# A change to a kernel

A Trainium2 kernel in Tile. Each change is traced through the code before it is run; then its result is given, and at the end why.

## The inputs

From the reference program:

~~~python
D_MODEL = 1024
BATCH = 1
SEQ = 512
DEPTH = 2
DEC_BATCH = 1
DEC_SEQ = 512
PAST_LEN = 128
HEAD_DIM = 64
GRID_W = 64
NA_HEADS = 4
NA_WIN_H = 8
NA_WIN_W = 16
SW_HEADS = 4
SW_KV_HEADS = 2
SW_HALF_WINDOW = 128
SW_BLOCK = 128
DIL_PAIRS = ((128, 1), (512, 4), (2048, 16))
DIL_HEADS_PER_GROUP = 2
DIL_HEADS = DIL_HEADS_PER_GROUP * len(DIL_PAIRS)
DIFF_HEADS = 4
DIFF_HALF = HEAD_DIM // 2
DIFF_Q_BLOCK = 128
T5_BUCKETS = 32
T5_MAX_DIST = 128
T5_B0 = 0
T5_C0 = T5_B0 + SW_HEADS
T5_D0 = T5_C0 + DIL_HEADS
T5_HEADS = T5_D0 + DIFF_HEADS
A_W = 3 * NA_HEADS * HEAD_DIM
B_W = (SW_HEADS + 2 * SW_KV_HEADS) * HEAD_DIM
C_W = 3 * DIL_HEADS * HEAD_DIM
D_W = 3 * DIFF_HEADS * HEAD_DIM
PROJ_WIDTH = A_W + B_W + C_W + D_W
SPLIT_POINTS = (A_W, A_W + B_W, A_W + B_W + C_W)
MIX_WIDTH = (NA_HEADS + SW_HEADS + DIL_HEADS + DIFF_HEADS) * HEAD_DIM
D_FF = 2816
RMS_EPS = 1e-6
NEG_INF = -1e30
kernel_name = 'hybrid_parallel_heads_bidir_encoder'
_drawn_inputs = setup_inputs
def setup_inputs(seed: int = 0) -> dict:
    key = jax.random.key(seed)
    ks = jax.random.split(key, 24)
    D = D_MODEL
    def nrm(k, shape, scale):
        return jax.random.normal(k, shape, jnp.float32) * scale
    return {
        'x_prompt': nrm(ks[0], (BATCH, SEQ, D), 1.0),
        'x_sample': nrm(ks[1], (DEC_BATCH, DEC_SEQ, D), 1.0),
        'c_prompt': nrm(ks[2], (BATCH, D), 1.0),
        'c_sample': nrm(ks[3], (DEC_BATCH, D), 1.0),
        'norm_attn_g': 1.0 + nrm(ks[4], (DEPTH, D), 0.05),
        'norm_ffn_g': 1.0 + nrm(ks[5], (DEPTH, D), 0.05),
        'w_ada': nrm(ks[6], (DEPTH, D, 6 * D), 0.5 * D ** -0.5),
        'b_ada': nrm(ks[7], (DEPTH, 6 * D), 0.02),
        'w_in': nrm(ks[8], (DEPTH, D, PROJ_WIDTH), D ** -0.5),
        'qkn_a': 1.0 + nrm(ks[9], (DEPTH, 2, HEAD_DIM), 0.05),
        'qkn_b': 1.0 + nrm(ks[10], (DEPTH, 2, HEAD_DIM), 0.05),
        'qkn_c': 1.0 + nrm(ks[11], (DEPTH, 2, HEAD_DIM), 0.05),
        'qkn_d': 1.0 + nrm(ks[12], (DEPTH, 2, DIFF_HALF), 0.05),
        'rpb_a': nrm(ks[13], (DEPTH, NA_HEADS, 2 * NA_WIN_H - 1, 2 * NA_WIN_W - 1), 0.1),
        'sink_b': nrm(ks[14], (DEPTH, SW_HEADS), 0.5),
        't5_table': nrm(ks[15], (T5_BUCKETS, T5_HEADS), 0.1),
        'lam_d': nrm(ks[16], (DEPTH, 4, DIFF_HALF), 0.1),
        'subln_d': 1.0 + nrm(ks[17], (DEPTH, HEAD_DIM), 0.05),
        'w_out': nrm(ks[18], (DEPTH, MIX_WIDTH, D), MIX_WIDTH ** -0.5),
        'w_up': nrm(ks[19], (DEPTH, D, 2 * D_FF), D ** -0.5),
        'conv_w': nrm(ks[20], (DEPTH, 3, 2 * D_FF), 0.3) + jnp.array([0.0, 1.0, 0.0], jnp.float32)[None, :, None],
        'conv_b': nrm(ks[21], (DEPTH, 2 * D_FF), 0.02),
        'w_down': nrm(ks[22], (DEPTH, D_FF, D), D_FF ** -0.5),
    }
def setup_inputs(seed=0):
    import zlib
    import numpy as np
    out = dict(_drawn_inputs(seed))
    spreads = {}
    factors = {'norm_attn_g': 8.0,
     'qkn_a': 8.0,
     'qkn_b': 8.0,
     'qkn_c': 8.0,
     'qkn_d': 8.0,
     'rpb_a': 8.0,
     'sink_b': 8.0,
     't5_table': 8.0,
     'lam_d': 8.0,
     'subln_d': 7.085,
     'conv_b': 6.144}
    for name, (base, spread) in spreads.items():
        noise = np.random.default_rng([zlib.crc32(name.encode()), seed]).standard_normal(out[name].shape)
        drawn = base * np.exp(spread * noise) if base else spread * noise
        out[name] = __import__('jax').numpy.asarray(drawn.astype(out[name].dtype))
    for name, factor in factors.items():
        out[name] = (out[name] * factor).astype(out[name].dtype)
    return out
~~~

## The kernel

This version passes the check below. Parts that the changes do not touch are left out, as marked.

~~~python
import math
from contextlib import ExitStack
import concourse.bass as bass
import concourse.tile as tile
from concourse import mybir
F32 = mybir.dt.float32
F32R = mybir.dt.float32r
I32 = mybir.dt.int32
AF = mybir.ActivationFunctionType
ALU = mybir.AluOpType
PSUM = bass.MemoryType.PSUM
DRAM = bass.MemoryType.DRAM
DEPTH = 2
D = 1024
T = 512
NG = 2
KC = D // 128
# ... lines 18 to 21 left out
UNITS = ["D0", "C0", "D1", "C1", "A0", "C2", "A1", "B0", "B1"]
CHUNK = {"A0": 0, "A1": 1, "B0": 2, "B1": 3, "C0": 4, "C1": 5, "C2": 6, "D0": 7, "D1": 8}
# ... lines 24 to 47 left out
def trunk_kernel(tc, xT, cT, w_ada, b_ada, norm_g, w_in, w_out, w_out9, w_up, w_down, conv, qkn, rpb,
                 amask, t5, onehot, tmask, sink, lam_d, subln, blk, ident_in, out):
    nc = tc.nc
    with ExitStack() as ctx:
        const = ctx.enter_context(tc.tile_pool(name="const", bufs=1))
        hp = ctx.enter_context(tc.tile_pool(name="hp", bufs=16))
        psum = ctx.enter_context(tc.tile_pool(name="psum", bufs=1, space=PSUM))
        dram = ctx.enter_context(tc.tile_pool(name="dram", bufs=1, space=DRAM))
        dma = nc.sync.dma_start
# ... lines 57 to 60 left out
        p_pp = lambda: ps("pp", 1)
# ... lines 62 to 64 left out
        ident = const.tile([128, 128], F32, name="ident")
# ... lines 66 to 71 left out
        snk = const.tile([128, DEPTH, 4], F32, name="snk")
        nsnk = const.tile([128, DEPTH, 4], F32, name="nsnk")
        sub_t = const.tile([128, DEPTH], F32, name="sub_t")
        lamv = const.tile([128, DEPTH, 2], F32, name="lamv")
# ... lines 76 to 78 left out
        def rsqrt(pool, src, n, inv):
            v = pool.tile([128, n], F32, name="rs_v", tag="rs_v", bufs=2)
            i1 = pool.tile([128, n], I32, name="rs_i", tag="rs_i", bufs=2)
            y = pool.tile([128, n], F32, name="rs_y", tag="rs_y", bufs=3)
            t = pool.tile([128, n], F32, name="rs_t", tag="rs_t", bufs=2)
            nc.vector.tensor_scalar(v, src, inv, EPS, op0=ALU.mult, op1=ALU.add)
            nc.vector.tensor_scalar(i1, v.bitcast(I32), 1, None, op0=ALU.logical_shift_right)
            nc.vector.tensor_scalar(y.bitcast(I32), i1, -1.0, 1597463007.0, op0=ALU.mult, op1=ALU.add)
            for _ in range(3):
                nc.vector.tensor_tensor(t, y, y, op=ALU.mult)
                nc.vector.scalar_tensor_tensor(t, t, -0.5, v, op0=ALU.mult, op1=ALU.mult)
                nc.vector.scalar_tensor_tensor(y, t, 1.5, y, op0=ALU.add, op1=ALU.mult)
            return y
        class Weights:
# ... lines 93 to 97 left out
            def split(self, s, cols):
                hi = self.pool.tile([128, self.width], F32R, name="whi", tag="whi", bufs=self.ring)
                lo = self.pool.tile([128, self.width], F32R, name="wlo", tag="wlo", bufs=self.ring)
# ... lines 101 to 111 left out
        def ada(W, pool, l, c6, tag=("ft", 5), bank=None):
            n = W.width // 512
            for half in range(2):
# ... lines 115 to 126 left out
                pt = p_pp()
                for d in range(4):
                    nc.tensor.transpose(pt[:, 4 * d:4 * d + 4], row[:2 * NG, d * 128:(d + 1) * 128], ident[:4, :4])
                t = pool.tile([128, 4, 4], F32, name="at4", tag="at4", bufs=1)
                nc.vector.tensor_copy(t.rearrange("p a b -> p (a b)"), pt[:, :16])
                m = mod[:, l, c6, 4 * half:4 * half + 4]
                nc.vector.tensor_tensor(m, t[:, :, 0:2], t[:, :, 2:4], op=ALU.add)
                nc.vector.tensor_tensor(
                    m, m, bada[:, l, c6 * 8 + 4 * half:c6 * 8 + 4 * half + 4, None].to_broadcast([128, 4, 2]),
                    op=ALU.add)
            if c6 in (1, 4):
                j = c6 // 3
                nc.vector.scalar_tensor_tensor(
                    ab[:, l, j], mod[:, l, c6], 1.0,
                    ng[:, l, j, :, None].to_broadcast([128, 8, 2]), op0=ALU.add, op1=ALU.mult)
        def square(pool, acc, x, first):
            if first:
                nc.scalar.activation(acc, x, AF.Square)
            else:
                sq = pool.tile([128, T], F32, name="n_sq", tag="ft")
                nc.scalar.activation(sq, x, AF.Square)
                nc.vector.tensor_tensor(acc, acc, sq, op=ALU.add)
        def norm_rstd(acc):
            pt = p_tp()
            for i in range(4):
                nc.tensor.matmul(pt[:, i:i + 1], acc[:, i * 128:(i + 1) * 128], ones, start=(i == 0),
                                 stop=True, skip_group_check=True)
            return rsqrt(const, pt[:, :4], 4, 1.0 / D)
        def norm_rows(r):
            pb = p_tp()
            for i in range(4):
                nc.tensor.transpose(pb[:, i * 128:(i + 1) * 128], r[:, i:i + 1].to_broadcast([128, 128]), ident)
            return pb
        def norm_scale(acc):
            return norm_rows(norm_rstd(acc))
        def norm_apply(pool, xg, pb, l, j, g):
            hs = []
            for k in range(KC):
                t = pool.tile([128, T], F32, name="n_t", tag="ft")
                nc.vector.scalar_tensor_tensor(t, xg[:, k], ab[:, l, j, k, g:g + 1], pb, op0=ALU.mult,
                                               op1=ALU.mult)
                hi = hp.tile([128, T], F32R, name="hh", tag="hh")
                lo = hp.tile([128, T], F32R, name="hl", tag="hl")
                sh = mod[:, l, 3 * j, k, g:g + 1]
                nc.scalar.activation(hi, t, AF.Identity, bias=sh)
                nc.vector.scalar_tensor_tensor(lo, t, sh, hi.bitcast(F32), op0=ALU.add, op1=ALU.subtract)
                hs.append((hi, lo))
# ... lines 174 to 180 stand in the diff
        tv = dram.tile([14, 1280], F32, name="tv")
        at_ctx = ExitStack()
        W = attention_weights(0)
        with tc.tile_pool(name="px0", bufs=5, reuse_waits="tile") as px:
            cs = px.tile([128, KC, NG], F32, name="cs", bufs=1)
            dma(cs, cT)
            dma2(ident, ident_in)
# ... lines 188 to 196 left out
            nc.scalar.activation(e, cs, AF.Exp, scale=-1.0)
            nc.vector.tensor_scalar(e, e, 1.0, None, op0=ALU.add)
            nc.vector.reciprocal(e, e)
            nc.vector.tensor_tensor(cs, cs, e, op=ALU.mult)
            nc.scalar.activation(csr[:, :, :NG], cs, AF.Copy)
# ... lines 202 to 211 left out
            hs = [norm_apply(px, xs[g], pbs[g], 0, 0, g) for g in range(NG)]
            for c6 in range(2, 6):
                ada(WA, px, 0, c6, bank=p_sc)
            for t_, src in ((blk_t, blk), (qg, qkn), (sub_t, subln)):
                dma2(t_, src)
            dma2(snk.rearrange("p a b -> p (a b)"),
# ... lines 218 to 227 left out
            for a, b in ((0, 512), (512, 1024), (1024, 1280)):
                pt = p_tp()
                nc.tensor.matmul(pt[:14, :b - a], t5_t, oh[:, a:b], start=True, stop=True)
                nc.vector.scalar_tensor_tensor(tm[:, a:b], pt[:14, :b - a], -1.0, tm[:, a:b], op0=ALU.mult,
                                               op1=ALU.add)
# ... lines 233 to 251 left out
            for m, i in MIXER.items():
                nc.vector.tensor_scalar(qg[:, :, i, 0], qg[:, :, i, 0], -GSCALE[m], None, op0=ALU.mult)
            nc.vector.tensor_scalar(nsnk, snk, -1.0, None, op0=ALU.mult)
            lt = px.tile([128, 32], F32, name="lt", bufs=1)
            for l in range(DEPTH):
                li = 0.8 - 0.6 * math.exp(-0.3 * l)
                ls = px.tile([128, 2], F32, name=f"ls{l}", bufs=1)
                for i in range(2):
                    nc.vector.scalar_tensor_tensor(lt, lam_t[:, l, 2 * i], 1.0, lam_t[:, l, 2 * i + 1],
                                                   op0=ALU.mult, op1=ALU.mult, accum_out=ls[:, i:i + 1])
                nc.scalar.activation(ls, ls, AF.Exp)
                nc.vector.memset(lamv[:, l, 0:1], 1.0)
                nc.vector.tensor_tensor(lamv[:, l, 1:2], ls[:, 1:2], ls[:, 0:1], op=ALU.subtract)
                nc.vector.tensor_scalar(lamv[:, l, 1:2], lamv[:, l, 1:2], -li, None, op0=ALU.add)
                nc.vector.tensor_scalar(sub_t[:, l:l + 1], sub_t[:, l:l + 1], 1.0 - li, None, op0=ALU.mult)
        for l in range(DEPTH):
            m_sp, x_sp0 = m_sps[l], x_sp0s[l]
            if l:
# ... lines 270 to 276 stand in the diff
                    return ap.tile([128, T], F32, name=name, tag="misc", bufs=2)
                def small(n, name, bufs=2):
# ... lines 279 to 285 stand in the diff
                        dma(b[:, :w], skew_read(t5s[h], w + 126, 127, w))
                        return b
                    w = m_tile("awin")
                    dma(b, amask)
                    dma(w[:, :489], skew_read(rps[l, 2 * n + i], 945, 456, 489))
                    wv = w[:, :504].rearrange("p (r x) -> p r x", x=63)[:, :, :48]
# ... lines 292 to 297 left out
                def bias_of(u, b, qb):
                    m, n = u[0], int(u[1])
                    if m == "D":
                        return b[:, 384 - 128 * qb:896 - 128 * qb]
                    if m == "A":
                        return (b[:, 0:256], b[:, 256:640], b[:, 256:640], b[:, 640:896])[qb]
                    if m == "C" and n > 0:
                        return b[:, :128]
                    return b[:, 128 if qb == 0 else 0:256 if qb == 3 else 384]
                cstat = {}
                def project(st):
                    u, g, wt = st.u, st.g, st.wt
# ... lines 310 to 316 stand in the diff
                    strided = u in ("C1", "C2")
                    vin = u[0] != "A"
                    per = 768 // Wd
                    for i in range(4):
                        if i:
                            yield
                        p = p_mm()
                        w_ = Wd if vin else nq
                        for k in range(KC):
                            wh, wl = (x[:, (k % per) * Wd:(k % per) * Wd + w_] for x in wt[k // per])
                            hh, hl = ((x[:, i:T:4] if strided else x[:, i * 128:(i + 1) * 128])
                                      for x in hs[g][k])
                            mm3(p[:, :w_], (hh, hl), (wh, wl), k == 0, k == KC - 1)
                        nc.scalar.activation(raw[:, i, :nq], p[:, :nq], AF.Copy)
                        if vin:
                            pv = p[:, nq:Wd].rearrange("p (h d) -> p h d", d=64)
                            nc.scalar.activation(V[:, i, :nh, 0], pv, AF.Copy)
                            nc.vector.tensor_tensor(V[:, i, :nh, 1], pv, V[:, i, :nh, 0].bitcast(F32),
                                                    op=ALU.subtract)
                    if not vin:
                        yield
                        p = p_mm()
                        for k in range(KC):
                            wh, wl = (x[:, (k % per) * Wd + nq:(k % per) * Wd + Wd] for x in wt[k // per])
                            mm3(p, (wh, wl), hs[g][k], k == 0, k == KC - 1)
                        yield
                        vT = m_tile("vT")
                        nc.scalar.activation(vT.rearrange("p (j r c) -> p j r c", j=4, r=8),
                                             p.rearrange("p (r j c) -> p j r c", r=8, j=4), AF.Copy)
                        pt = p_pp()
                        for i in range(4):
                            nc.tensor.transpose(pt[:, i * 128:(i + 1) * 128], vT[:, i * 128:(i + 1) * 128], ident)
                        pv = pt.rearrange("p (i h d) -> p i h d", i=4, h=2)
                        nc.scalar.activation(V[:, :, :, 0], pv, AF.Copy)
                        for h in range(2):
                            nc.vector.tensor_tensor(V[:, :, h, 1], pv[:, :, h], V[:, :, h, 0].bitcast(F32),
                                                    op=ALU.subtract)
                def prepare(st):
                    u, raw, nq = st.u, st.raw, st.nq
                    mi = MIXER[u[0]]
                    hd = 32 if u[0] == "D" else 64
# ... lines 358 to 364 stand in the diff
                                                sq[:, :2 * nq].rearrange("p (h d) -> p h d", d=hd),
                                                axis=mybir.AxisListType.X, op=ALU.add)
                    yield
                    r = rsqrt(ap, ss, 4 * n, 1.0 / hd)
                    for i in range(0, 4, 2):
                        rv = raw[:, i:i + 2, :nq].rearrange("p i (h d) -> p i h d", d=hd)
# ... lines 371 to 384 stand in the diff
                        pt = p_pp()
                        for i in range(4):
                            if u[0] == "A":
                                o = pt.rearrange("p (j r c) -> p r j c", j=4, r=8)[:nch, 2 * i:2 * i + 2]
                            else:
                                o = pt[:nch, i * 128:(i + 1) * 128]
                            nc.tensor.transpose(o, raw[:, i, j * 128:j * 128 + nch], ident)
                        g_ = qg[:nch, l, mi, j:j + 1]
                        hi = ap.tile([128, T], F32R, name="pr_h", tag="pr_h", bufs=2)
                        lo = ap.tile([128, T], F32R, name="pr_l", tag="pr_l", bufs=2)
                        nc.scalar.activation(hi[:nch], pt[:nch], AF.Copy, scale=g_)
# ... lines 396 to 411 stand in the diff
                    nc.scalar.activation(hi[:, :n], pt[:, :n], AF.Copy)
                    nc.vector.tensor_tensor(lo[:, :n], pt[:, :n], hi[:, :n].bitcast(F32), op=ALU.subtract)
                    return hi, lo
                def softmax(s, p, b, n, mn, den, init):
                    nc.vector.tensor_tensor_reduce(s[:, :n], p, b, 1.0, init, op0=ALU.add, op1=ALU.min,
                                                   accum_out=mn)
# ... lines 418 to 424 stand in the diff
                                                o.rearrange("p (j r c) -> p j r c", r=8, j=4)[b:b + 64],
                                                t.rearrange("p (j r c) -> p j r c", r=8, j=4)[b:b + 64], op=ALU.add)
                    else:
                        nc.vector.tensor_tensor(mx[b:b + 64], o[b:b + 64], t[b:b + 64], op=ALU.add)
                def band_scores(st, s):
# ... lines 430 to 436 stand in the diff
                        sd = s_tile()
                        pd = p_sc()
                    for qb in range(4):
                        if qb:
                            yield
                        lo, hi = (qb, qb + 1) if diag else (max(qb - 1, 0), min(qb + 2, 4))
                        n = (hi - lo) * 128
                        if diag:
                            p = pd[:, lo * 128:hi * 128]
                            sv = sd[:, lo * 128:hi * 128]
                        else:
                            p = p_sc()[:, :n]
                            sv = s_tile()
                        qq = q[:, qb * 128:(qb + 1) * 128]
                        nc.tensor.matmul(p, qq, kh[:, lo * 128:hi * 128], start=True, stop=False)
                        nc.tensor.matmul(p, qq, kl[:, lo * 128:hi * 128], start=False, stop=True)
# ... lines 453 to 467 stand in the diff
                    o = p_ov()
                    if u in ("C1", "C2"):
                        yield
                        pt = p_tp()
                        for c in range(4):
                            nc.tensor.transpose(pt[:, c * 128:(c + 1) * 128], S[c][0], ident)
                        ph, pl = split_pt(pt, T)
                        for c in range(4):
                            sl = slice(c * 128, (c + 1) * 128)
                            vv = st.V[:, c, vh].rearrange("p a d -> p (a d)")
                            nc.tensor.matmul(o[:, sl], vv, ph[:, sl], start=True, stop=False)
                            nc.tensor.matmul(o[:, sl], vv, pl[:, sl], start=False, stop=True)
                    else:
                        for kb in range(4):
                            if kb:
                                yield
                            q0, q1 = max(kb - 1, 0), min(kb + 2, 4)
                            pt = p_tp()
                            for qb in range(q0, q1):
                                sv, lo = S[qb]
                                nc.tensor.transpose(pt[:, (qb - q0) * 128:(qb - q0 + 1) * 128],
                                                    sv[:, (kb - lo) * 128:(kb - lo + 1) * 128], ident)
                            n = (q1 - q0) * 128
                            ph, pl = split_pt(pt, n)
                            vv = st.V[:, kb, vh].rearrange("p a d -> p (a d)")
                            sl = slice(q0 * 128, q1 * 128)
                            nc.tensor.matmul(o[:, sl], vv, ph[:, :n], start=(kb == 0), stop=False,
                                             skip_group_check=True)
                            nc.tensor.matmul(o[:, sl], vv, pl[:, :n], start=False, stop=(kb == 3),
                                             skip_group_check=True)
                    put_head(u, o, s, st.mx)
                def diff_scores(st, s, qp):
                    A = st.A[s, qp] = []
# ... lines 501 to 507 stand in the diff
                            q, k_ = st.q[2 * s + half], st.k[2 * s + half]
# ... lines 509 to 522 stand in the diff
                    if qp == 0:
                        st.o = p_ov()
                    o = st.o
                    for kp in range(2):
                        if kp:
                            yield
                        pt = p_tp()
                        for a in range(2):
                            for i in range(2):
                                kb = 2 * kp + a
                                nc.tensor.transpose(pt[:, (2 * a + i) * 128:(2 * a + i + 1) * 128],
                                                    A[i][:, kb * 128:(kb + 1) * 128], ident)
                        ph, pl = split_pt(pt, T)
                        for a in range(2):
                            vv = st.V[:, 2 * kp + a, s].rearrange("p a d -> p (a d)")
                            sl = slice(qp * 256, (qp + 1) * 256)
                            first = kp == 0 and a == 0 and qp == 0
                            last = kp == 1 and a == 1
                            nc.tensor.matmul(o[:, sl], vv, ph[:, a * 256:(a + 1) * 256], start=first,
                                             stop=False, skip_group_check=True)
                            nc.tensor.matmul(o[:, sl], vv, pl[:, a * 256:(a + 1) * 256], start=False,
# ... lines 544 to 571 stand in the diff
                    rows = m_tile("crow")
                    nc.vector.tensor_copy(rows[:4], p[:4])
                    p = p_pp()
                    for c in range(4):
                        nc.tensor.transpose(p[:, 4 * c:4 * c + 4], rows[:4, c:T:4], ident[:4, :4])
                    pv = p[:, :16].rearrange("p (c z) -> p c z", z=4)
# ... lines 578 to 586 stand in the diff
                    ee = small(24, "cee", 1).rearrange("p (n c j) -> p n c j", n=3, c=4)
                    for n in range(3):
                        nc.vector.tensor_tensor(ee[:, n], m2, mn[:, n], op=ALU.subtract)
                    nc.scalar.activation(ee, ee, AF.Exp)
                    nc.vector.tensor_tensor(den, den, ee, op=ALU.mult)
                    sm = small(8, "csm").rearrange("p (c j) -> p c j", c=4)
                    nc.vector.tensor_tensor(sm, den[:, 0], den[:, 1], op=ALU.add)
                    nc.vector.tensor_tensor(sm, sm, den[:, 2], op=ALU.add)
                    nc.vector.reciprocal(sm, sm)
                    for n in range(3):
                        w = small(8, "cw")
                        wv = w.rearrange("p (c j) -> p c j", c=4)
                        nc.vector.tensor_tensor(wv, ee[:, n], sm, op=ALU.mult)
                        ex = m_tile("cex")
                        nc.vector.tensor_copy(ex.rearrange("p (z d) -> p z d", d=64),
                                              w[:, :, None].to_broadcast([128, 8, 64]))
# ... lines 603 to 608 stand in the diff
                        fv = fin.rearrange("p (i c) -> p c i", c=4)
                        pv = pb.rearrange("p (c i) -> p c i", c=4)
                        mv = mx.rearrange("p (i c) -> p c i", c=4) if n == 0 else mx.rearrange("p (c i) -> p c i", c=4)
                        nc.vector.tensor_tensor(fv, mv, pv, op=ALU.mult)
                        dma(m_sp[:, g, 4 + n], fin)
# ... lines 614 to 637 stand in the diff
                    c = 768 // Wd * Wd
                    n = 8 * Wd
                    o = UOFF[st.u]
                    st.wt = []
                    for a in range(0, n, c):
                        if a:
                            yield
                        st.wt.append(W.load(w_in[l, :, o + a:o + min(a + c, n)], min(c, n - a)))
                def biases(st):
                    u, n = st.u, int(st.u[1])
                    if l == 0:
                        if u[0] == "B":
                            for h in range(2 * n, 2 * n + 2):
                                skew_t5(h)
                        elif u[0] == "C":
                            for h in range(4 + 2 * n, 6 + 2 * n):
                                skew_t5(h)
                        elif u[0] == "A":
# ... lines 656 to 658 left out
                    st.bias = [load_bias(u, s) for s in range(2)]
                    yield
# ... lines 661 to 671 left out
                def put(gen, t0, t1, n):
                    for i in range(n):
                        plan.append((t0 + (t1 - t0) * i / n, len(plan), gen))
                def late(f, st):
                    yield from f(st)
                def lproject(st):
                    st.wt = st.first.wt
                    yield from project(st)
                def lprepare(st):
                    st.bias = st.first.bias
                    yield from prepare(st)
                for i, st in enumerate(steps):
                    u = st.u
                    if st.g == 0:
                        nw = 3 if u[0] == "B" else 4
                        put(weights(st), i - 3, i - 2, nw)
                        put(biases(st), i - 1.2, i - 1, 1)
                    put(lproject(st), i - 2, i - 1, 6 if u[0] == "A" else 4)
                    put(lprepare(st), i - 1, i - 0.3, 4)
                    put(begin(st), i, i, 1)
                    if u[0] == "D":
                        tasks = [(diff_scores, diff_values, (s, qp)) for s in range(2) for qp in range(2)]
                        ns = nv = 2
                    else:
                        tasks = [(band_scores, band_values, (s,)) for s in range(2)]
                        ns = 4
                        nv = 2 if u in ("C1", "C2") else 4
                    h = 1.0 / len(tasks)
# ... lines 700 to 706 stand in the diff
                def mixed(g, c):
                    s = W.stage()
                    dma(s[:, :T], m_sp[:, g, c])
                    hi = hp.tile([128, T], F32R, name="hh", tag="hh")
                    lo = hp.tile([128, T], F32R, name="hl", tag="hl")
                    nc.scalar.activation(hi, s[:, :T], AF.Copy)
                    nc.gpsimd.tensor_tensor(lo, s[:, :T], hi.bitcast(F32), op=ALU.subtract)
                    return hi, lo
                ms = [[], []]
                def mixed_all(g, cs):
                    for c in cs:
                        ms[g].append(mixed(g, c))
                        yield
                def outproj0():
                    half = KC // 2
                    xo = {}
                    acc = s_tile("n_acc")
                    def done(d, first):
                        sq = s_tile("n_sq") if not first else acc
                        nc.scalar.activation(sq, xo[d], AF.Square)
                        if not first:
                            nc.vector.tensor_tensor(acc, acc, sq, op=ALU.add)
                        dma(x_sp0[:, d], xo[d])
                    def add(d, p):
                        nc.vector.scalar_tensor_tensor(xo[d], p, mod[:, l, 2, d, 0:1], xo[d], op0=ALU.mult,
                                                       op1=ALU.add)
                    for d in range(KC):
                        wa = W.load(w_out[l, d, :, :768], 768)
                        wb = W.load(w_out[l, d, :, 768:1024], 256)
                        if d == half:
                            w9 = W.load(w_out9[l, :, :half * 128], half * 128)
                            w9b = W.load(w_out9[l, :, half * 128:], half * 128)
                        p = p_mm()
                        for c in range(MIXC - 1):
                            w, cc = (wa, c) if c < 6 else (wb, c - 6)
                            mm3(p, tuple(x[:, cc * 128:(cc + 1) * 128] for x in w), ms[0][c], c == 0,
# ... lines 743 to 749 stand in the diff
                            mm3(p, tuple(x[:, dd * 128:(dd + 1) * 128] for x in w9b), ms[0][8], False, True)
                            xo[d] = m_tile("xo")
                        dma(xo[d], x_old[:, 0, d])
                        add(d, p)
                        if d >= half:
                            done(d, d == half)
                        yield
                    for d in range(half):
                        p = p_mm()
                        mm3(p, tuple(x[:, d * 128:(d + 1) * 128] for x in w9), ms[0][8], True, True)
                        add(d, p)
                        done(d, False)
                    st0.r = norm_rstd(acc)
                    yield
# ... lines 764 to 774 stand in the diff
                    assert next(gen, None) is None
            with ExitStack() as ff_ctx:
                W = Weights(ff_ctx.enter_context(tc.tile_pool(name=f"wf{l}", bufs=1, reuse_waits="tile")), 1024, 6, 3)
                fp = ff_ctx.enter_context(tc.tile_pool(name=f"ff{l}", bufs=5, reuse_waits="tile"))
                cw = fp.tile([128, 2 * NF, 4], F32, name="cw", bufs=1)
                dma(cw, conv[:, l])
# ... lines 781 to 786 left out
                def add_x(g, d, p, gate, acc):
                    nc.vector.scalar_tensor_tensor(xs[g][:, d], p, mod[:, l, gate, d, g:g + 1], xs[g][:, d],
                                                   op0=ALU.mult, op1=ALU.add)
# ... lines 790 to 792 left out
                dma(s[:, :T], m_sp[:, 1, last])
                m9 = (fp.tile([128, T], F32R, name="gh", tag="gh", bufs=8),
                      fp.tile([128, T], F32R, name="gl", tag="gl", bufs=8))
                nc.scalar.activation(m9[0], s[:, :T], AF.Copy)
# ... lines 797 to 799 left out
                pb = norm_rows(st0.r)
                h0 = norm_apply(fp, xs[0], pb, l, 1, 0)
# ... lines 802 to 808 left out
                hs = [h0, norm_apply(fp, xs[1], norm_scale(acc), l, 1, 1)]
                def up(f, half, g, w, tt):
                    p = p_mm()
                    for k in range(KC):
                        mm3(p, tuple(x[:, k * 128:(k + 1) * 128] for x in w), hs[g][k], k == 0, k == KC - 1)
                    t = fp.tile([128, T], F32, name="t", tag="ft")
                    c4 = cw[:, 2 * f + half]
                    nc.scalar.activation(t, p, AF.Identity, scale=c4[:, 1:2], bias=c4[:, 3:4])
                    nc.vector.scalar_tensor_tensor(t[:, 1:], p[:, :T - 1], c4[:, 0:1], t[:, 1:],
                                                   op0=ALU.mult, op1=ALU.add)
                    nc.vector.scalar_tensor_tensor(t[:, :T - 1], p[:, 1:], c4[:, 2:3], t[:, :T - 1],
                                                   op0=ALU.mult, op1=ALU.add)
                    tt[half, g] = t
                def glu(g, tt):
# ... lines 823 to 825 left out
                    hi = fp.tile([128, T], F32R, name="gh", tag="gh", bufs=8)
                    lo = fp.tile([128, T], F32R, name="gl", tag="gl", bufs=8)
# ... lines 828 to 873 left out
                hs = nhs
# ... lines 875 to 879 left out
def constants():
# ... lines 881 to 885 left out
    r1, r2 = np.arange(1024) - 511, np.arange(256) - 127
# ... lines 887 to 892 left out
    for j, kbs in ((0, (0, 1)), (1, (0, 1, 2)), (3, (2, 3))):
        qc = 16 * j + c
        lo = np.clip(qc - 8, 0, 48)
# ... lines 896 to 902 left out
def layout(i):
# ... lines 904 to 921 left out
    last = CHUNK[UNITS[-1]]
# ... lines 923 to 966 left out
~~~

## The check

Each version is built for the chip and then run in the instruction-level simulator with its race detector on. The run must end, and the outputs must be finite and agree with the reference within bounds. A version can fail by a data race, a semaphore race, a deadlock, NaN or inf, wrong values, a read of memory that it has not written, or a refusal by the build. The simulator fills memory that was never written with NaN and refuses most reads of bytes that still belong to an earlier tile. Tile gives a tile its slot at its first write; tiles of one tag take their slots in the order in which the code first writes them, while other ready work may be reordered; a deadlock over slots is found when the kernel is built. The race detector takes semaphore waits and drains, with what follows from them, as order. Queue order serves between TensorE's matmuls and transposes, except in the row-tile case below; on another engine it does not order a compute instruction's write after an earlier compute instruction's read, whatever the distance. It also counts as data races, when nothing orders them, two engines on one PSUM bank and 32-partition quadrant, reads included; two matmuls from different row tiles of one tiling mode into one bank and quadrant; and two Pool instructions in which different Q7 cores both read or both write the same 16 partitions, the cores being counted from each operand's start partition. A wait on an engine's compute instruction covers its earlier compute instructions. Most reads of SBUF or PSUM bytes last written under another tensor's name are refused, padding included.

## Change 1, to the kernel above

~~~diff
--- before.py
+++ after.py
@@ -174,7 +174,7 @@
             return hs
         def attention_weights(l):
             return Weights(at_ctx.enter_context(tc.tile_pool(name=f"wa{l}", bufs=1, reuse_waits="tile")),
-                           768, 6, 2, nc.gpsimd)
+                           768, 6, 1, nc.gpsimd)
         x_sp = dram.tile([128, NG, KC, T], F32, name="x_sp")
         x_sp0s = [dram.tile([128, KC, T], F32, name=f"x_sp0{l}") for l in range(DEPTH)]
         m_sps = [dram.tile([128, NG, MIXC, T], F32, name=f"m_sp{l}") for l in range(DEPTH)]
@@ -270,7 +270,8 @@
                 W = attention_weights(l)
             with at_ctx:
                 ap = at_ctx.enter_context(tc.tile_pool(name=f"at{l}", bufs=2, reuse_waits="tile"))
-                S_BUFS = 6
+                S_BUFS = 5
+                RAW = 2
                 def s_tile(name="S"):
                     return ap.tile([128, T], F32, name=name, tag="S", bufs=S_BUFS)
                 def m_tile(name):
@@ -279,7 +280,8 @@
                     return ap.tile([128, n], F32, name=name, bufs=bufs)
                 def load_bias(u, i):
                     m, n = u[0], int(u[1])
-                    b = ap.tile([128, 896], F32, name="bias", tag="bias", bufs=2)
+                    wide = m in "AD"
+                    b = ap.tile([128, 896 if wide else 384], F32, name="bias", tag="bias" if wide else "biasn", bufs=2)
                     if m != "A":
                         h = {"B": 0, "C": 4, "D": 10}[m] + 2 * n + i
                         w = T5N[h]
@@ -310,7 +312,7 @@
                     Wd = unit_width(u)
                     nq = Wd - (64 if u[0] == "B" else 128)
                     nv = Wd - nq
-                    raw = ap.tile([128, 4, 256], F32, name="raw", bufs=2)
+                    raw = ap.tile([128, 4, 256], F32, name="raw", bufs=RAW)
                     V = ap.tile([128, 4, 2, 2, 64], F32R, name="V", bufs=3)
                     st.raw, st.V, st.nq = raw, V, nq
                     nh = nv // 64
@@ -358,7 +360,7 @@
                     n = nq // hd
                     ss = small(4 * n, "ss")
                     for i in range(0, 4, 2):
-                        sq = m_tile("sq")
+                        sq = ap.tile([128, T], F32, name="sq", tag="sq", bufs=2)
                         sv = sq[:, :2 * nq].rearrange("p (i c) -> p i c", i=2)
                         nc.gpsimd.tensor_tensor(sv, raw[:, i:i + 2, :nq], raw[:, i:i + 2, :nq], op=ALU.mult)
                         nc.vector.tensor_reduce(ss[:, i * n:(i + 2) * n],
@@ -371,14 +373,13 @@
                         nc.gpsimd.tensor_tensor(
                             rv, rv, r[:, i * n:(i + 2) * n].rearrange("p (i h) -> p i h", i=2)[:, :, :, None]
                             .to_broadcast([128, 2, n, hd]), op=ALU.mult)
-                    def stacked(order, nh):
-                        tiles = [ap.tile([128, 2, T], F32R, name="stk", tag="stk", bufs=7)
-                                 for _ in range((nh + 1) // 2)]
+                    def stack_tiles(n):
+                        return [ap.tile([128, 2, T], F32R, name="stk", tag="stk", bufs=7) for _ in range(n)]
+                    def stacked(order, nh, slots):
                         for e, part in enumerate(order):
                             for h in range(nh):
-                                dma(tiles[h // 2][e * hd:(e + 1) * hd, h % 2].bitcast(F32),
-                                    part[h * hd:(h + 1) * hd].bitcast(F32))
-                        return [tiles[h // 2][:, h % 2] for h in range(nh)]
+                                dma(slots[h][e * hd:(e + 1) * hd].bitcast(F32), part[h * hd:(h + 1) * hd].bitcast(F32))
+                        return slots
                     for j in range(2):
                         yield
                         nch = nq - 128 if j else 128
@@ -396,16 +397,18 @@
                         nc.vector.scalar_tensor_tensor(lo[:nch], pt[:nch], g_, hi[:nch].bitcast(F32), op0=ALU.mult,
                                                        op1=ALU.subtract)
                         if hd == 32:
+                            sl = [t[:, e] for t in stack_tiles(2) for e in range(2)]
                             if j == 0:
-                                st.q = stacked((hi, lo, hi), 4)
+                                st.q = stacked((hi, lo, hi), 4, sl)
                             else:
-                                st.k = stacked((hi, hi, lo), 4)
+                                st.k = stacked((hi, hi, lo), 4, sl)
                         elif j == 0:
-                            st.q = stacked((hi, lo), 2)
+                            st.q = stacked((hi, lo), 2, [t[:, e] for t in stack_tiles(1) for e in range(2)])
                         else:
                             nk = 1 if u[0] == "B" else 2
-                            st.kh = stacked((hi, hi), nk)
-                            st.kl = stacked((lo, lo), nk)
+                            sl = [t[:, e] for t in stack_tiles(nk) for e in range(2)]
+                            st.kh = stacked((hi, hi), nk, sl[0::2])
+                            st.kl = stacked((lo, lo), nk, sl[1::2])
                 def split_pt(pt, n):
                     hi = ap.tile([128, T], F32R, name="pth", tag="pth", bufs=2)
                     lo = ap.tile([128, T], F32R, name="ptl", tag="ptl", bufs=2)
@@ -418,7 +421,7 @@
                     nc.scalar.activation(s[:, :n], s[:, :n], AF.Exp, scale=-1.0, bias=mn, accum_out=den)
                 def put_head(u, o, s, mx):
                     a, b = (64, 0) if s == 0 else (0, 64)
-                    t = ap.tile([128, T], F32, name="ot", tag="ot", bufs=1)
+                    t = m_tile("ot")
                     nc.scalar.activation(t[b:b + 64], o[a:a + 64], AF.Copy)
                     if u[0] == "A":
                         nc.vector.tensor_tensor(mx.rearrange("p (r j c) -> p j r c", r=8, j=4)[b:b + 64],
@@ -430,7 +433,7 @@
                     u = st.u
                     q, ki = st.q[s], 0 if u[0] == "B" else s
                     kh, kl = st.kh[ki], st.kl[ki]
-                    mn, den = st.stat[s]
+                    mn, den = st.mn[:, :, s], st.den[:, :, s]
                     diag = u in ("C1", "C2")
                     S = st.S[s] = []
                     if diag:
@@ -453,15 +456,11 @@
                         h = 2 * int(u[1]) + s
                         init = nsnk[:, l, h:h + 1] if u[0] == "B" else 3e38
                         softmax(sv, p, bias_of(u, st.bias[s], qb), n, mn[:, qb:qb + 1], den[:, qb:qb + 1], init)
-                        if u[0] in "AB":
-                            if u[0] == "B":
-                                es = small(1, "es")
-                                nc.scalar.activation(es, mn[:, qb:qb + 1], AF.Exp, bias=snk[:, l, h:h + 1])
-                                nc.vector.tensor_tensor(den[:, qb:qb + 1], den[:, qb:qb + 1], es, op=ALU.add)
-                            rd = small(1, "rd")
-                            nc.vector.reciprocal(rd, den[:, qb:qb + 1])
-                            nc.scalar.activation(sv[:, :n], sv[:, :n], AF.Copy, scale=rd)
                         S.append((sv, lo))
+                    if u[0] == "B":
+                        es = small(4, "es")
+                        nc.scalar.activation(es, mn, AF.Exp, bias=snk[:, l, h:h + 1])
+                        nc.vector.tensor_tensor(den, den, es, op=ALU.add)
                 def band_values(st, s):
                     u, S = st.u, st.S[s]
                     vh = 0 if u[0] == "B" else s
@@ -501,7 +500,6 @@
                     for qb in (2 * qp, 2 * qp + 1):
                         if qb % 2:
                             yield
-                        den = small(2, "dden")
                         mn = small(2, "dmn")
                         SS = []
                         for half in range(2):
@@ -509,14 +507,15 @@
                             p = p_sc()
                             nc.tensor.matmul(p, q[:96, qb * 128:(qb + 1) * 128], k_[:96], start=True, stop=True)
                             sv = s_tile()
+                            dn = st.den if half == 0 else st.den2
                             softmax(sv, p, bias_of(st.u, st.bias[s], qb), T, mn[:, half:half + 1],
-                                    den[:, half:half + 1], 3e38)
+                                    dn[:, qb, s:s + 1], 3e38)
                             SS.append(sv)
-                        rd = small(2, "drd")
-                        nc.vector.reciprocal(rd, den)
-                        nc.vector.tensor_tensor(rd, rd, lamv[:, l], op=ALU.mult)
-                        nc.gpsimd.tensor_tensor(SS[1], SS[1], rd[:, 1:2].to_broadcast([128, T]), op=ALU.mult)
-                        nc.vector.scalar_tensor_tensor(SS[0], SS[0], rd[:, 0:1], SS[1], op0=ALU.mult, op1=ALU.add)
+                        rd = small(1, "drd")
+                        nc.vector.reciprocal(rd, st.den2[:, qb, s:s + 1])
+                        nc.vector.scalar_tensor_tensor(rd, rd, st.den[:, qb, s:s + 1], lamv[:, l, 1:2], op0=ALU.mult,
+                                                       op1=ALU.mult)
+                        nc.vector.scalar_tensor_tensor(SS[0], SS[1], rd, SS[0], op0=ALU.mult, op1=ALU.add)
                         A.append(SS[0])
                 def diff_values(st, s, qp):
                     A = st.A[s, qp]
@@ -544,28 +543,49 @@
                                              stop=last, skip_group_check=True)
                     if qp == 1:
                         put_head(st.u, o, s, st.mx)
-                def diff_norm(mx, fin):
+                def spread(f, name):
+                    ex = m_tile(name)
+                    nc.gpsimd.tensor_copy(ex.rearrange("p (i d) -> p i d", d=64),
+                                          f[:, :, None].to_broadcast([128, 8, 64]))
+                    pb = p_pp()
+                    for i in range(4):
+                        nc.tensor.transpose(pb[:, i * 128:(i + 1) * 128], ex[:, i * 128:(i + 1) * 128], ident)
+                    return pb
+                def head_scale(st):
+                    r = small(8, "hr")
+                    nc.vector.reciprocal(r, st.den.rearrange("p q s -> p (q s)"))
+                    yield
+                    pb = spread(r, "hex")
+                    mx = st.mx
+                    if st.u[0] == "A":
+                        mv = mx.rearrange("p (r j c) -> p j r c", r=8, j=4)
+                        nc.vector.tensor_tensor(mv, mv, pb.rearrange("p (j r c) -> p j r c", j=4, r=8), op=ALU.mult)
+                    else:
+                        nc.vector.tensor_tensor(mx, mx, pb, op=ALU.mult)
+                def diff_norm(st):
+                    mx = st.mx
                     sq = m_tile("dsq")
                     nc.scalar.activation(sq, mx, AF.Square)
+                    r1 = small(8, "hr")
+                    nc.vector.reciprocal(r1, st.den.rearrange("p q s -> p (q s)"))
                     pt = p_pp()
                     for i in range(4):
                         nc.tensor.matmul(pt[:, 2 * i:2 * i + 2], sq[:, i * 128:(i + 1) * 128], blk_t, start=(i == 0),
                                          stop=True, skip_group_check=True)
-                    r = rsqrt(ap, pt[:, :8], 8, 1.0 / 64)
-                    ex = m_tile("dex")
-                    nc.vector.tensor_copy(ex.rearrange("p (i d) -> p i d", d=64),
-                                          r[:, :, None].to_broadcast([128, 8, 64]))
-                    pb = p_pp()
-                    for i in range(4):
-                        nc.tensor.transpose(pb[:, i * 128:(i + 1) * 128], ex[:, i * 128:(i + 1) * 128], ident)
-                    nc.vector.scalar_tensor_tensor(fin, mx, sub_t[:, l:l + 1], pb, op0=ALU.mult, op1=ALU.mult)
+                    t = small(8, "hs")
+                    nc.vector.tensor_tensor(t, pt[:, :8], r1, op=ALU.mult)
+                    nc.vector.tensor_tensor(t, t, r1, op=ALU.mult)
+                    r = rsqrt(ap, t, 8, 1.0 / 64)
+                    nc.vector.tensor_tensor(r1, r1, r, op=ALU.mult)
+                    yield
+                    pb = spread(r1, "dex")
+                    nc.vector.scalar_tensor_tensor(mx, mx, sub_t[:, l:l + 1], pb, op0=ALU.mult, op1=ALU.mult)
                 def merge(g):
                     mn = small(24, "cmn", 1).rearrange("p (n c j) -> p n c j", n=3, c=4)
                     den = small(24, "cden", 1).rearrange("p (n c j) -> p n c j", n=3, c=4)
                     st0 = small(16, "cst0", 1).rearrange("p (q z) -> p q z", z=4)
                     for j in range(2):
-                        nc.vector.tensor_copy(st0[:, :, j], cstat["C0", g, j][0])
-                        nc.vector.tensor_copy(st0[:, :, 2 + j], cstat["C0", g, j][1])
+                        nc.vector.tensor_copy(st0[:, :, 2 * j:2 * j + 2], cstat["C0", g][j])
                     p = p_pp()
                     for qb in range(4):
                         nc.tensor.transpose(p[:4, qb * 128:(qb + 1) * 128], st0[:, qb], ident)
@@ -578,9 +598,8 @@
                     nc.vector.tensor_copy(mn[:, 0], pv[:, :, 0:2])
                     nc.vector.tensor_copy(den[:, 0], pv[:, :, 2:4])
                     for n in (1, 2):
-                        for j in range(2):
-                            nc.vector.tensor_copy(mn[:, n, :, j], cstat[f"C{n}", g, j][0])
-                            nc.vector.tensor_copy(den[:, n, :, j], cstat[f"C{n}", g, j][1])
+                        nc.vector.tensor_copy(mn[:, n], cstat[f"C{n}", g][0])
+                        nc.vector.tensor_copy(den[:, n], cstat[f"C{n}", g][1])
                     m2 = small(8, "cm2").rearrange("p (c j) -> p c j", c=4)
                     nc.vector.tensor_tensor(m2, mn[:, 0], mn[:, 1], op=ALU.min)
                     nc.vector.tensor_tensor(m2, m2, mn[:, 2], op=ALU.min)
@@ -603,6 +622,7 @@
                         pb = p_pp()
                         for c in range(4):
                             nc.tensor.transpose(pb[:, c * 128:(c + 1) * 128], ex[:, c * 128:(c + 1) * 128], ident)
+                        yield
                         mx = ap.tile([128, T], F32, name="mxr", tag="mx", bufs=3)
                         dma(mx, m_sp[:, g, 4 + n])
                         fin = ap.tile([128, T], F32, name="fin", tag="mx", bufs=3)
@@ -614,24 +634,22 @@
                 def begin(st):
                     st.mx = ap.tile([128, T], F32, name="mx", tag="mx", bufs=3)
                     st.S, st.A = {}, {}
-                    if st.u[0] != "D":
-                        tg, nb = ("C", 14) if st.u[0] == "C" else ("", 4)
-                        st.stat = [(ap.tile([128, 4], F32, name="mn", tag="mn" + tg, bufs=nb),
-                                    ap.tile([128, 4], F32, name="den", tag="den" + tg, bufs=nb)) for s in range(2)]
+                    tg, nb = ("C", 7) if st.u[0] == "C" else ("", 3)
+                    st.mn, st.den = (ap.tile([128, 4, 2], F32, name=t, tag=t + tg, bufs=nb) for t in ("mn", "den"))
+                    if st.u[0] == "D":
+                        st.den2 = ap.tile([128, 4, 2], F32, name="den2", bufs=2)
                     yield
                 def finish(st):
                     u, g = st.u, st.g
-                    if u[0] == "D":
-                        fin = ap.tile([128, T], F32, name="fin", tag="mx", bufs=3)
-                        diff_norm(st.mx, fin)
-                        dma(m_sp[:, g, CHUNK[u]], fin)
+                    if u[0] != "C":
+                        yield from diff_norm(st) if u[0] == "D" else head_scale(st)
                     else:
-                        dma(m_sp[:, g, CHUNK[u]], st.mx)
-                        if u[0] == "C":
-                            for s in range(2):
-                                cstat[u, g, s] = st.stat[s]
-                            if u == "C2":
-                                merge(g)
+                        yield
+                    dma(m_sp[:, g, CHUNK[u]], st.mx)
+                    if u[0] == "C":
+                        cstat[u, g] = st.mn, st.den
+                        if u == "C2":
+                            yield from merge(g)
                     yield
                 def weights(st):
                     Wd = unit_width(st.u)
@@ -700,7 +718,8 @@
                     for j, (fs, fv, args) in enumerate(tasks):
                         put(fs(st, *args), i + j * h, i + (j + 1) * h, ns)
                         put(fv(st, *args), i + (j + 1) * h, i + (j + 2) * h, nv)
-                    put(finish(st), i + 1 + h, i + 1 + h, 1)
+                    fin = i + 1 + h
+                    put(finish(st), fin, fin + (0.6 if u == "C2" else 0.1), 5 if u == "C2" else 2)
                 last = CHUNK[UNITS[-1]]
                 others = [c for c in range(MIXC) if c != last]
                 x_old = xT if l == 0 else x_sp
@@ -743,7 +762,7 @@
                                 c == MIXC - 2 and d < half)
                         if d < half:
                             if d % 2 == 0:
-                                xt = ap.tile([128, 2, T], F32, name="xt", tag="raw", bufs=2)
+                                xt = ap.tile([128, 2, T], F32, name="xt", tag="raw", bufs=RAW)
                             xo[d] = xt[:, d % 2]
                         else:
                             dd = d - half
@@ -764,11 +783,11 @@
                 st0 = steps[0]
                 n_ = len(steps)
                 put(mixed_all(0, others), n_ - 2.3, n_ - 1.9, 8)
-                put(mixed_all(0, [last]), n_ - 0.49, n_ - 0.48, 1)
+                put(mixed_all(0, [last]), n_ - 0.44, n_ - 0.43, 1)
                 put(mixed_all(1, others), n_ - 0.8, n_ + 0.2, 8)
                 o0 = outproj0()
                 put(o0, n_ - 1.9, n_ - 0.5, 4)
-                put(o0, n_ - 0.45, n_ + 0.5, 5)
+                put(o0, n_ - 0.42, n_ + 0.5, 5)
                 for _, _, gen in sorted(plan, key=lambda p: p[:2]):
                     next(gen, None)
                 for _, _, gen in plan:
~~~

### Trace

1. Hunks in order.
- `attention_weights`: fourth `Weights` argument 2 -> 1.
- `S_BUFS` 6 -> 5; `RAW = 2` is a name for the old value.
- `load_bias`: B and C go to tag `biasn`, 384 wide.
- `sq` leaves tag `misc` for its own tag.
- `stk`: kh and kl are interleaved per head.
- `put_head`: `ot` moves into `misc`.
- Statistics become `[128,4,2]` tiles.
- A/B normalisation moves from the scores to `head_scale`; D scales by den0 in `diff_norm`.
- `spread` uses a Pool copy and `pp`.
- `merge` gains a yield while `pb` (tag `pp`, one buffer) is live.
- `finish` is split into 2 or 5 parts; `mixed_all(0,[last])` and `o0` move.

2. D algebra. The old A was S0/den0 + lam·S1/den1. The new `rd` is (1/den2)·den·lam, so A = S0 + S1·lam·den0/den1, which is den0 times the old value. `diff_norm` multiplies the square sums by `r1` twice, takes rsqrt, then sets `r1*r`. The result is equal. `pt[:, 2*i:2*i+2]` has order (q, s), and so does `den "p q s -> p (q s)"`. All eight den and den2 columns come from `dn[:, qb, s:s+1]` over qb 0..3 and s 0..1, so nothing unwritten is read.

3. A/B algebra. `spread` puts f[q,s] at ex column q·128+s·64+d. Transposed, that is row s·64+d, block q. `put_head` places s=0 on rows 0-63 and s=1 on rows 64-127, which matches. For A, both `mv` and `pb` are viewed as p j r c. The B sink term is added once for all four qb after the loop, before `finish`. Each multiply has one PSUM input (`pb`), which the Trainium skill's PSUM page allows for VectorE. The Pool copy in `spread` touches only SBUF.

4. stk. For A, `sl` has 4 entries: kh = t0[0], t1[0] and kl = t0[1], t1[1]. First writes go t0, t1. B takes `sl[0::2]` of two entries, one head. D keeps its four tiles. Every row later read is written: 96 for D, 128 otherwise.

5. Merge statistics. `st0[:, :, 0:2]` is mn and `2:4` is den, which agrees with `pv[:, :, 0:2]` and `2:4`. Tag `mnC` has 7 buffers against 6 live tiles.

6. Do the generator counts fit? C2 `finish` stops at the first yield, the yields at n=0, 1 and 2, then the last: 5. The others stop twice: 2. With n_=18, step 16 finishes at 17.5 and 17.55, and its DMA is in the second part. The read by `mixed_all(0,[last])` is at 17.56. Ordered.

7. Is `pb` held across the yield a cycle? For step 10, merge runs at 11.62, 11.74, 11.86, 11.98. Project(13), an A unit, runs its vT part at 11.833 and wants `pp` while pb(n=1) is live. pb(n=1) is freed by the multiply at 11.86, which needs mxr, fin and a DMA, none of them on vT. Slot order in `mx` puts mx11 (written 11.75) first, and its `ot` precedes vT in `misc`. No cycle.

8. S with 5 slots. Band: v(kb0) and s(qb0) make 5 live. v(kb1) is the last read of S0, then s(qb1) takes its slot. Band to D: 4 plus 2 is 6, so the second D tile waits for v(kb1), which does not need it. At the tail, acc (17.58) waits for v0(kb1), and sq6 (17.948) waits for v1(kb1) at 18.125, holding an `xo` in `misc`; v1(kb1) needs neither. S alone closes.

9. `biasn` at 384: `bias_of` reads at most `384` for B and C0 and 128 for C1/C2. The T5N values are left out; the reads show no need for more.

10. Stage ring of 1. The attention call passes `768, 6, 1` after the pool: width, then `ring` for whi/wlo, then the count that fits `W.stage()`. The class head is left out, but `self.width` and `self.ring` account for the other two. Question: does a holder of the sole stage ever wait for something that needs a later stage?

`mixed` does `s = W.stage()`, `dma(s[:, :T], ...)`, then `nc.scalar.activation(hi, s[:, :T], ...)`, with hi from `hp` tag `hh`, 16 buffers. Count the `hh` tiles of the tail. The 16 of hs[0] and hs[1] are free once project(17) ends, near 16. Then:
- `mixed_all(0, others)` at 15.7..16.05: 8 tiles.
- `mixed_all(1, others)` at 17.2, 17.325, 17.45: 3 tiles, total 11.
- `mixed_all(0,[last])` at 17.56: total 12.
- `mixed_all(1, others)` at 17.575, 17.7, 17.825, 17.95: total 16.
- `mixed_all(1, others)` at 18.075: the 17th.

11. Who frees a slot for the 17th? The ms[1] tiles serve group 1 after this phase. ms[0][8] is read by the `for d in range(half)` loop at the end. ms[0][0..7] are read in every d of `for d in range(KC)` by `mm3(..., ms[0][c], ...)`, so last at d=7. Times of `o0`: d=0..3 in the first four calls; then 17.58 (d4), 17.764 (d5), 17.948 (d6), 18.132 (d7), 18.316 (rest). d=7 comes after 18.075.

12. d=7 begins with `wa = W.load(w_out[l, d, :, :768], 768)`, which must bring fp32 weights through a stage before `split(s, cols)` makes whi/wlo. The load body is left out, but `split` takes the same kind of `s`. With one stage slot and first writes in code order, the stage of the 18.075 mixed is written before wa's. It is released only after its activation into hi and its subtract into lo. That activation waits for an `hh` slot, which waits for d=7's matmuls with ms[0][0], which wait for wa(d=7), which waits for the stage. The ring closes.

13. Could reordering break it? The stage tile gets its slot at its DMA, whose data (C, A, B or D of group 1) is already stored, and tag order keeps it ahead of wa(7). Every d=7 matmul needs wa or wb, both behind that stage. With two stages, one stayed stuck while wa and wb passed through the other, so the old count was the one that kept this open. `hl` has the same 17 against 16.

14. Space. Stage -3072 B, S -2048, biasn +3072, sq +4096, ot -2048: about zero, less a few hundred bytes of small tiles. The total cannot be formed.

15. Weighing. The arithmetic, counts, layouts and operands hold. The slot cycle between the single weight stage and the 16 `hh` slots occurs in layer 0 on every order the tags allow, and is met at build. What remains uncertain is the unseen body of `Weights`. The forecast is a deadlock.

Verdict before the run: it deadlocks (chance of passing: 12 in 100).

### Result

The version deadlocked.

~~~text
DeadlockException: Deadlock detected!
Tile s_7957 (needed by I-7958, InstDMACopy from kernel.py::106) is waiting for a slot of tag 's' (without tag= or offset=, a tile's tag is its name) of pool 'wa0' (bufs=1); all of that tag's slots are held by s_7941.
Tile hh_7943 (needed by I-7945, InstActivation from kernel.py::731) is waiting for a slot of tag 'hh' (without tag= or offset=, a tile's tag is its name) of pool 'hp' (bufs=16); all of that tag's slots are held by hh_7105, hh_7155, hh_7161, hh_7167, hh_7194, hh_7200, hh_7232, hh_7238, hh_7617, hh_7639, hh_7666, hh_7699, hh_7705, hh_7784, hh_7853, hh_7927.
If the tiles on a line above must be live at the same time, raise bufs= for their tag or give some of them another tag.
  line 981, in kernel: with _tile.TileContext(nc, schedule_with_timeline_sim=True) as tc:
~~~

## Trying a fix

Steps 10 to 12 found it. hh_7943 is the 17th `hh` tile, written at 18.075, against 16 held; s_7941 is its stage; s_7957 is the weight stage waiting behind it. The repair must put that write after d=7 at 18.132, which keeps the single stage.

~~~diff
--- before.py
+++ after.py
@@ -785,5 +785,5 @@
                 put(mixed_all(0, others), n_ - 2.3, n_ - 1.9, 8)
                 put(mixed_all(0, [last]), n_ - 0.44, n_ - 0.43, 1)
-                put(mixed_all(1, others), n_ - 0.8, n_ + 0.2, 8)
+                put(mixed_all(1, others), n_ - 0.7, n_ + 0.3, 8)
                 o0 = outproj0()
                 put(o0, n_ - 1.9, n_ - 0.5, 4)
~~~

The eighth group 1 call moves to 18.175, so 8 + 7 + 1 = 16 `hh` and `hl` tiles precede d=7. Its weight stages come first, and its matmuls free the slot for the 17th. All group 1 data read is stored by then, and buffer sizes stay as they are. What remains is a fault hidden behind the deadlock: the unread `T5N` widths, or a race in the new head scaling. Chance of passing: 77 in 100.

The patched version passed the check.

The pass confirms that the new order of first writes opens the ring in both layers with one stage. This cures the fault by moving first writes alone; the group 1 reloads are planned 0.1 later. "The repair must put that write after d=7" is too strong: a 17th `hh` and `hl` buffer would break the wait too, if the space allows it; that was not run. That s_7941 is that call's stage is inferred, with `W.stage` left out. Nothing was run on a chip.

## Why change 1 failed

The deciding rule, from the message and the terms of the check: a tile waits until a slot of its tag is released, and slots of a tag go in first-write order. Before the change two stages protected these lines: only one `mixed` call goes beyond 16, so one stage could stay stuck while the other carried the d=7 weights.

On a chip. The build stops while the instructions are being ordered, so no program exists and nothing reaches a chip.

The trace in hindsight. The forecast was right, and steps 10 to 12 decided it. The message bears out both ends, and pool `wa0` the layer 0 named in step 15.

One sentence of step 13 is false as written: not every d=7 matmul needs `wa` or `wb`, because the one with `ms[0][8]` reads `w9b`. The cycle stands, since the matmuls with `ms[0][0..7]` all read `wa` or `wb`, and only their last reads free the next `hh` slot.

Step 10 inferred the meaning of the fourth argument, and step 12 the staging inside the load, from left-out lines; the message settles them with `s`, bufs=1, and a waiting InstDMACopy. Step 14 could form no total; the patched version keeps every buffer size and passed, so the space suffices and the narrower `biasn` holds. The algebra and operands of steps 2 to 5 passed with it. No second fault showed.

To carry over. When a staging ring shared by two producers is cut, count the destination tiles that the readers of its stages still need. If as many stages as the ring has buffers are held by readers that wait for slots which only work fed by a later stage frees, the ring closes; with one buffer, one such reader is enough.
